# A change to a kernel

A Trainium2 kernel in Tile for eight cores. Each change is traced through the code before it is run; then its result is given, and at the end why.

## The inputs

From the reference program:

~~~python
D_MODEL = 2048
BATCH = 1
SEQ = 256
DEPTH = 1
D_MIX = D_MODEL
RET_HEADS = 8
RET_DK = 128
RET_DV = 128
RET_QK_WIDTH = RET_HEADS * RET_DK
RET_WIDTH = RET_HEADS * RET_DV
RET_CHUNK = 128
SWA_HEADS = 16
SWA_KV_HEADS = 2
SWA_HEAD_DIM = 64
SWA_WIDTH = SWA_HEADS * SWA_HEAD_DIM
SWA_KV_WIDTH = SWA_KV_HEADS * SWA_HEAD_DIM
WINDOW = 128
MEM_LEN = 256
XA_HEADS = 4
XA_HEAD_DIM = D_MODEL // XA_HEADS
D_FF = 5632
ROPE_THETA = 10000.0
EPS = 1e-6
IN_SIZES = [RET_QK_WIDTH, RET_QK_WIDTH, RET_WIDTH, RET_WIDTH, SWA_WIDTH, SWA_KV_WIDTH, SWA_KV_WIDTH]
IN_COLS = sum(IN_SIZES)
IN_SPLITS = [int(v) for v in np.cumsum(IN_SIZES)[:-1]]
kernel_name = "hymba_retention_swa_macaron_block"
_drawn_inputs = setup_float32
def setup_float32(seed: int = 0) -> dict:
    key = jax.random.key(0)
    ks = jax.random.split(key, 24)
    f32 = jnp.float32
    L, D = DEPTH, D_MODEL
    def w(k, shape, fan_in):
        return jax.random.normal(k, shape, f32) * (fan_in ** -0.5)
    def gain(k, shape):
        return 1.0 + 0.02 * jax.random.normal(k, shape, f32)
    return {
        "x": jax.random.normal(ks[0], (BATCH, SEQ, D), f32),
        "mem": jax.random.normal(ks[1], (BATCH, MEM_LEN, D), f32),
        "ffn1_norm": gain(ks[2], (L, D)),
        "ffn1_w_gate": w(ks[3], (L, D, D_FF), D),
        "ffn1_w_up": w(ks[4], (L, D, D_FF), D),
        "ffn1_w_down": w(ks[5], (L, D_FF, D), D_FF),
        "mix_norm": gain(ks[6], (L, D)),
        "w_in": w(ks[7], (L, D, IN_COLS), D),
        "ret_gn_gain": gain(ks[8], (L, RET_WIDTH)),
        "swa_sinks": 0.5 * jax.random.normal(ks[9], (L, SWA_HEADS), f32),
        "w_out": w(ks[10], (L, D_MIX, D), D_MIX),
        "xa_norm": gain(ks[11], (L, D)),
        "mem_norm": gain(ks[12], (L, D)),
        "xa_wq": w(ks[13], (L, D, D), D),
        "xa_wkv": w(ks[14], (L, D, 2 * D), D),
        "xa_wo": w(ks[15], (L, D, D), D),
        "ffn2_norm": gain(ks[16], (L, D)),
        "ffn2_w_gate": w(ks[17], (L, D, D_FF), D),
        "ffn2_w_up": w(ks[18], (L, D, D_FF), D),
        "ffn2_w_down": w(ks[19], (L, D_FF, D), D_FF),
        "final_norm": gain(ks[20], (D,)),
    }
def setup_float32(seed=0):
    import zlib
    import numpy as np
    out = dict(_drawn_inputs(seed))
    spreads = {}
    factors = {'ffn1_norm': 5.414,
     'mix_norm': 3.41,
     'ret_gn_gain': 7.801,
     'swa_sinks': 62.656,
     'xa_norm': 8.0,
     'mem_norm': 8.0,
     'ffn2_norm': 7.964,
     'final_norm': 8.242}
    for name, (base, spread) in spreads.items():
        noise = np.random.default_rng([zlib.crc32(name.encode()), seed]).standard_normal(out[name].shape)
        drawn = base * np.exp(spread * noise) if base else spread * noise
        out[name] = __import__('jax').numpy.asarray(drawn.astype(out[name].dtype))
    for name, factor in factors.items():
        out[name] = (out[name] * factor).astype(out[name].dtype)
    return out
def setup_inputs():
    return {k: jnp.asarray(v).astype(jnp.bfloat16) for k, v in setup_float32(0).items()}
~~~

## The kernel

This version passes the check below. Parts that the changes do not touch are left out, as marked.

~~~python
import numpy as np
import ml_dtypes
from concourse import mybir
import concourse.bass as bass
from concourse.expressions import smin
from concourse.replica_groups import get_cc_xor_peer_info
G8 = [list(range(8))]
G2 = [[0, 1], [2, 3], [4, 5], [6, 7]]
BF = mybir.dt.bfloat16
F16 = mybir.dt.float16
F32 = mybir.dt.float32
AF = mybir.ActivationFunctionType
ALU = mybir.AluOpType
AX = mybir.AxisListType
ET = mybir.EngineType
EPS = 1e-6
DUMP = None
def input_shard_spec():
    A = ("core_a", "core_b", "hbm")
    return {
        "ffn1_w_gate": (None, None, A),
        "ffn1_w_up": (None, None, A),
        "ffn1_w_down": (None, A, None),
        "ffn2_w_gate": (None, None, A),
# ... lines 25 to 36 left out
def make_tables():
    d = np.arange(128)
    pos = np.arange(256, dtype=np.float32)
    def rope_tab(dim):
        inv = (10000.0 ** (-np.arange(0, dim, 2, dtype=np.float32) / dim)).astype(np.float32)
        ang = pos[None, :] * inv[:, None]
        c, s = np.cos(ang), np.sin(ang)
        cc = np.concatenate([c, c], 0)
        ss = np.concatenate([-s, s], 0)
        return np.tile(cc, (128 // dim, 1)), np.tile(ss, (128 // dim, 1))
# ... lines 47 to 79 left out
def kernel(tc, ins, outs):
# ... lines 81 to 88 left out
    def dump(name, ap):
        if DUMP is not None:
            DUMP(name, ap)
    SYNC = mybir.DependencyInfo(mybir.DependencyClass.Sync, mybir.DependencyReason.DATA)
    clk = dict(pe=0.0, dma=0.0, last=None)
    def mm(o, lhsT, rhs, start=True, stop=True):
        clk["pe"] += o.free_size() * (0.00052 if lhsT.dtype != F32 else 0.0021)
        clk["last"] = nc.tensor.matmul(o, lhsT, rhs, start=start, stop=stop)
    def tr(o, src, eye):
        clk["pe"] += 0.066
        clk["last"] = nc.tensor.transpose(o, src, eye)
    def xdma(us, pre=0.8, post=1.4):
        clk["dma"] = max(clk["dma"], clk["pe"] + pre) + us
        return clk["dma"] + post
# ... lines 103 to 108 left out
    ):
        def ps(dt=F32, n=512, name="ps"):
            return pp.tile([128, n], dt, name=name, tag="ps")
        def at(shape, dt, name, tag=None, bufs=None):
            return ap.tile(list(shape), dt, name=name, tag=tag or name, bufs=bufs)
        def big(name, shape, dt):
            return at(shape, dt, name, "big8", 3)
        def s4(name, shape, dt):
            return at(shape, dt, name, "s4", 7)
        def hg4(name):
            return at((128, 16, 128), F16, name, "hg4", 4)
        def two(name, shape, dt):
            return at(shape, dt, name, "two", 2)
        def one(name, shape=(128, 256), dt=F32):
            return at(shape, dt, name, "one", 6)
        def half(name, shape=(128, 128), dt=F32):
            return at(shape, dt, name, "half", 12)
        def qtr(name, shape=(128, 128), dt=F16):
            return at(shape, dt, name, "qtr", 6)
        def col(name, n=2):
            return at((128, n), F32, name, "col", 32)
        xtok = big("xtok", [128, 2, 2048], BF)
        xv = ins["x"][0].rearrange("(t p) n -> p t n", p=128)
        eyeb = at([128, 128], BF, "eyeb")
# ... lines 133 to 145 left out
        CROW = (0, 128, 320, 448, 576, 256)
        GOFF = (0, 128, 768, 896, 1024)
        UOFF = (1152, 1280, 384, 512, 640)
        SEGS = (("gate", 0, 320, 0), ("up", 256, 448, 320), ("gate", 320, 384, 768), ("up", 0, 256, 1152))
        def gu_tile(n):
            return [wp.tile([128, 4, 1408], BF, name=f"{n}_w{q}", tag="wgu", bufs=4) for q in range(4)]
        def gu_load(W, n, k0, kn, seg):
            nm, lo, wd, dst = SEGS[seg]
            v = ins[f"{n}_w_{nm}"][0].rearrange("(k p) n -> p k n", p=128)
            kk = k0 % 4
            return nc.sync.dma_start(out=W[k0 // 4][:, kk : kk + kn, dst : dst + wd], in_=v[:, k0 : k0 + kn, lo : lo + wd])
        def w8(name, shape=(128, 16, 256)):
            return wp.tile(list(shape), BF, name=name, tag="w8", bufs=7)
# ... lines 159 to 175 left out
        def later(us, f):
            loads.append((us, f))
# ... lines 178 to 185 left out
        def ld_win(s, kc):
            if kc == 0:
                win[s] = w8(f"win{s}")
            return nc.sync.dma_start(out=win[s][:, 8 * kc : 8 * kc + 8], in_=wiv[:, 8 * kc : 8 * kc + 8, bass.ds(segoff[s], 256)])
# ... lines 190 to 201 left out
        def ld(key, f):
            def go():
                late[key], ins_ = f()
                return ins_
            return go
        def ld_mtok():
            t = big("mtok", [128, 2, 2048], BF)
            return t, nc.sync.dma_start(out=t[:], in_=ins["mem"][0].rearrange("(t p) n -> p t n", p=128))
        def ld_wkv(i):
            t = w8(f"wkv{i}")
            return t, nc.sync.dma_start(out=t[:], in_=ins["xa_wkv"][0].rearrange("(k p) n -> p k n", p=128)[:, :, bass.ds(pid * 256 + 2048 * i, 256)])
        def ld_wout():
            t = w8("wout")
            return t, nc.sync.dma_start(out=t[:], in_=ins["w_out"][0].rearrange("(k p) n -> p k n", p=128))
        def ld_wq():
            t = w8("wq", (128, 8, 512))
            return t, nc.sync.dma_start(out=t[:], in_=ins["xa_wq"][0].rearrange("(k p) n -> p k n", p=128))
        wov = ins["xa_wo"][0].rearrange("(k p) (s m c) -> p k s m c", p=128, s=8, m=2)
        def ld_wo(k):
            late[f"wo{k}"] = True
            if k == 0:
                late["wo"] = w8("wo", (128, 4, 1024))
            return nc.sync.dma_start(out=late["wo"][:, k].rearrange("p (s c) -> p s c", s=8), in_=wov[:, k, :, bass.ds(mm_, 1), :].rearrange("p s m c -> p s (m c)"))
        def ld_gu2(q, sg):
            late[f"gu{q}{sg}"] = True
            if q == 0 and sg == 0:
                late["f2W"] = gu_tile("f2")
            return gu_load(late["f2W"], "ffn2", 4 * q, 4, sg)
        def ld_dn2(c):
            late[f"dn{c}"] = True
            if c % 2 == 0:
                late[f"f2d{c // 2}"] = w8(f"f2d{c // 2}", (128, 2, 8, 256))
            t = late[f"f2d{c // 2}"]
            v = ins["ffn2_w_down"][0].rearrange("(r x) n -> x r n", x=704)
            if c < 5:
                return nc.sync.dma_start(out=t[:, c % 2], in_=v[CROW[c] : CROW[c] + 128])
            return nc.sync.dma_start(out=t[0:64, 1], in_=v[256:320])
        def gu2(qs, sgs=range(4)):
            for q in qs:
                for sg in sgs:
                    later(1.2, lambda q=q, sg=sg: ld_gu2(q, sg))
        later(3.2, ld("wk", lambda: ld_wkv(0)))
        gu2((0, 1))
        later(3.2, ld("wv", lambda: ld_wkv(1)))
        later(3.2, ld("wq", ld_wq))
        later(3.2, ld("wout", ld_wout))
        gu2((2,))
        for k in range(4):
            later(1.6, lambda k=k: ld_wo(k))
        gu2((3,))
        for c in range(6):
            later(1.6, lambda c=c: ld_dn2(c))
        def pump(force=None):
            while loads and clk["dma"] < clk["pe"] + 2.0:
                us, f = loads.pop(0)
                before = set(late)
                i = f()
                tc.add_manual_dep(i.ins, clk["last"].ins.name, SYNC, reason="pace")
                clk["dma"] = max(clk["dma"], clk["pe"]) + us
                for key in set(late) - before:
                    avail[key] = clk["dma"] + 2.2
        eye16, prot, pswa, cmat = (t16[:, 128 * i : 128 * i + 128] for i in range(4))
        cosr, sinr, coss, sins = (t16[:, 512 + 256 * i : 768 + 256 * i] for i in range(4))
        ones32 = at([128, 128], F32, "ones32")
        nc.vector.memset(ones32[:], 1.0)
        onesb = at([128, 128], BF, "onesb")
        nc.vector.memset(onesb[:], 1.0)
        mhalf = at([128, 2], F32, "mhalf")
        nc.vector.memset(mhalf[:], -0.5)
        eye32 = at([128, 128], F32, "eye32")
        nc.vector.tensor_copy(eye32[:], eyeb[:])
        gT = at([128, 25], F32, "gT")
        gX = at([128, 16], F32, "gX")
        g_own = {n: gT[:, 16 + 2 * i : 18 + 2 * i] for i, n in enumerate(("mix", "xa", "ffn2", "final"))}
        hgn = at([128, 1], F32, "hgn")
        sinkb = at([128, 2], F32, "sinkb")
        def rstd_col(ssum, name, n=1, scale=1.0 / 2048):
            ms = col(name + "_ms", n)
            nc.vector.tensor_scalar(ms[:], ssum, scale, EPS, ALU.mult, ALU.add)
            r = col(name, n)
            nc.gpsimd.tensor_tensor(r[:], ms[:], mhalf[:, 0:n], ALU.pow)
            return r
        def diag(c, name):
            dg = half(name + "_dg")
            nc.vector.tensor_scalar(dg[:], eye32[:], c, None, ALU.mult)
            return dg
        def spread(cols, name):
            pb = ps()
            for i, c in enumerate(cols):
                mm(pb[:, i * 128 : i * 128 + 128], ones32[:], diag(c, name)[:])
            return pb
        def rho_bc(rho, name):
            pb = spread([rho[:]], name)
            o = half(name + "_bc")
            nc.vector.tensor_copy(o[:], pb[:, 0:128])
            return o
        def tok_ssq(tok, t, name):
            ssq = col(name + "_ssq", 1)
            junk = s4("junk", [128, 2048], BF)
            nc.scalar.activation(junk[:], tok[:, t], AF.Square, accum_out=ssq[:])
            return ssq
        hgx, rx, h0 = [None, None], [None, None], [None, None]
        rhox, sx, isx = [None, None], [None, None], [None, None]
        def x_transposes(T):
            hx = hg4(f"hgx{T}")
            for q in range(2):
                pt = ps(BF, 1024)
                for k in range(8):
                    tr(pt[:, k * 128 : k * 128 + 128], xtok[:, T, (8 * q + k) * 128 : (8 * q + k) * 128 + 128], eyeb[:])
                if q == 0:
                    nc.vector.tensor_tensor(hx[:, 0:8, :], pt[:].rearrange("p (k t) -> p k t", k=8), gX[:, 0:8, None].to_broadcast([128, 8, 128]), ALU.mult)
                else:
                    for k in range(8, 16):
                        nc.scalar.activation(hx[:, k, :], pt[:, (k - 8) * 128 : (k - 7) * 128], AF.Copy, scale=gX[:, k : k + 1])
            hgx[T] = hx
        def x_stats(T):
            r = rstd_col(tok_ssq(xtok, T, "x")[:], f"rsx{T}")
            s = col("sxc", 1)
            nc.vector.tensor_scalar(s[:], r[:], 1.0, None, ALU.min)
            ri = col("rmsx", 1)
            nc.vector.reciprocal(ri[:], r[:])
            isx[T] = at([128, 1], F32, f"isx{T}")
            nc.vector.tensor_scalar(isx[T][:], ri[:], 1.0, None, ALU.max)
            rx[T] = (r, s)
            xo = half("xown", (128, 256), BF)
            nc.vector.tensor_copy(xo[:], xtok[:, T, bass.ds(pid * 256, 256)])
            h0[T] = xo
# ... lines 329 to 341 left out
        GROUPS = ((0, 1), (2, 3), (4, 5))
        def ffn_mm(pt, W, hg, gi, k):
            Wk = W[k // 4][:, k % 4]
            st, sp_ = k == 0, k == 15
            if gi < 2:
                a, b = GROUPS[gi]
                offs = (GOFF[a], GOFF[b], UOFF[a], UOFF[b])
            else:
                offs = (GOFF[4], UOFF[4], 256)
            for i, o in enumerate(offs):
                mm(pt[:, i * 128 : i * 128 + 128], Wk[:, o : o + 128], hg[:, k, :], start=(st and i == 0), stop=(sp_ and i == len(offs) - 1))
        def glu(pt, gi, rho):
            n = 2 if gi < 2 else 1
            def part(g, u, rg, ru, shape, dst):
                sl = slice(0, shape[0])
                gs = one("gs")
                us = half("us", (128, 256), F16)
                th = half("th", (128, 256), F16)
                w = half("w", (128, 256), F16)
                v = lambda t: t[sl, 0 : 128 * n].rearrange("p (a b) -> p a b", a=n)
                nc.vector.tensor_tensor(v(gs), g.rearrange("p (a b) -> p a b", a=n), rg, ALU.mult)
                nc.scalar.activation(th[sl, 0 : 128 * n], gs[sl, 0 : 128 * n], AF.Tanh, scale=0.5)
                nc.vector.tensor_tensor(v(us), u.rearrange("p (a b) -> p a b", a=n), ru, ALU.mult)
                nc.vector.scalar_tensor_tensor(w[sl, 0 : 128 * n], th[sl, 0 : 128 * n], 1.0, gs[sl, 0 : 128 * n], ALU.add, ALU.mult)
                nc.vector.tensor_tensor(dst, w[sl, 0 : 128 * n], us[sl, 0 : 128 * n], ALU.mult)
            hl = half(f"hid{gi}", (128, 256), F16)
            bc = lambda lo, hi, m: rho[lo:hi, None, :].to_broadcast([hi - lo, m, 128])
            if gi < 2:
                part(pt[:, 0:256], pt[:, 256:512], bc(0, 128, 2), bc(0, 128, 2), (128, 256), hl[:])
            else:
                part(pt[:, 0:128], pt[:, 128:256], bc(0, 128, 1), bc(0, 128, 1), (128, 128), hl[:, 0:128])
                part(pt[0:64, 256:384], pt[64:128, 256:384], bc(0, 64, 1), bc(64, 128, 1), (64, 128), hl[0:64, 128:256])
            return hl
        def residual(po, h, name, factor):
            hn = at([128, 2, 128], F32, name, "hs", 4)
            nc.vector.scalar_tensor_tensor(hn[:].rearrange("p b t -> p (b t)"), po, factor, h[:].rearrange("p b t -> p (b t)"), ALU.mult, ALU.add)
            return hn
        def gather(pairs, us, stream):
            with tc.collective(replica_groups=G8, shared_outs=[d for d, _ in pairs], sems=len(pairs), stream=stream) as cc:
                for i, (d, s_) in enumerate(pairs):
                    inc = cc.remote_dma_broadcast_einops(d, s_, remote_sem=cc.sems[i], repeat="R p f -> S p R f")
                    cc.wait_inc(cc.sems[i], inc, acquire=[d])
            return xdma(us)
        def alltoall(dst, src, us, stream):
            with tc.collective(replica_groups=G8, shared_outs=[dst], sems=1, stream=stream) as cc:
                inc = cc.remote_dma_broadcast_einops(dst, src, remote_sem=cc.sems[0], rearrange="R p S f -> S p R f")
                cc.wait_inc(cc.sems[0], inc, acquire=[dst])
            return xdma(us)
        def norm_send(h, gain, name, T):
            hg = hg4("hg_" + name)
            loc = half("hgloc", (128, 2, 128), F16)
            for b in range(2):
                nc.vector.scalar_tensor_tensor(loc[:, b], h[:, b], gain[:, b : b + 1], sx[T][:], ALU.mult, ALU.mult)
            at_ = gather([(hg[:].rearrange("p (r b) t -> p r (b t)", b=2), loc[:].rearrange("p b t -> p (b t)"))], 1.5, T)
            return hg, at_
        def square(h):
            sq = half("sq", (128, 2, 128), BF)
            nc.scalar.activation(sq[:], h[:], AF.Square)
            return sq
        def ssq_send(sq, T):
            pr_ = ps()
            for b in range(2):
                mm(pr_[0:1, 0:128], onesb[:, 0:1], sq[:, b], start=(b == 0), stop=(b == 1))
            row = half("ssrow", (1, 128))
            nc.vector.tensor_copy(row[:], pr_[0:1, 0:128])
            rows = half("ssr", (8, 128))
            with tc.collective(replica_groups=G8, shared_outs=[rows[:]], sems=1, stream=2 + T) as cc:
                inc2 = cc.remote_dma_broadcast_einops(rows[:], row[:], remote_sem=cc.sems[0], repeat="R p f -> S (R p) f")
                cc.wait_inc(cc.sems[0], inc2, acquire=[rows[:]])
            return rows
        def ssq_done(rows, name, T=None):
            pc = ps()
            mm(pc[:, 0:1], rows[:], ones32[0:8, 0:1])
            r = rstd_col(pc[:, 0:1], "rs_" + name)
            if T is None:
                return r
            rho = col("rho_" + name, 1)
            nc.vector.tensor_tensor(rho[:], r[:], isx[T][:], ALU.mult)
            return rho
        pg = ps(BF, 1024)
        tr(pg[:, 0:16], growx[:], eyeb[0:16, 0:16])
        nc.vector.tensor_copy(gX[:], pg[:, 0:16])
        x_transposes(0)
        fp = [[ps(name="fps") for _ in range(3)] for _ in range(2)]
        for k in range(4):
            for gi in range(3):
                ffn_mm(fp[0][gi], f1W, hgx[0], gi, k)
        x_transposes(1)
        pg = ps(BF, 1024)
        tr(pg[:, 0:25], grow[:], eyeb[0:25, 0:25])
        x_stats(0)
        x_stats(1)
        nc.vector.tensor_copy(gT[:], pg[:, 0:25])
        nc.vector.tensor_scalar(hgn[:], gT[:, 24:25], 0.5, None, ALU.mult)
        pk = ps()
        mm(pk[:, 0:2], onesb[0:1, :], sinkr[:])
        nc.vector.tensor_copy(sinkb[:], pk[:, 0:2])
        for k in range(4, 8):
# ... lines 440 to 444 left out
        for k in range(8, 16):
# ... lines 446 to 448 left out
            if k >= 14:
                x_spread(k - 14)
        clk["dma"] = clk["pe"] + 1.0
        shared = {}
        class Task:
            def __init__(self, gen, prio):
                self.gen, self.prio, self.ready, self.after = gen, prio, clk["pe"], ()
        done = set()
        def swa(T):
# ... lines 458 to 461 left out
            SQ, SKV = shared["SQ", T], shared["SKV", T]
# ... lines 463 to 521 left out
        def rope(direct, rotated, cosT, sinT, name):
            t1, t2 = one("t1"), one("t2")
            nc.vector.tensor_tensor(v2(t2[:]), v2(rotated), bc2(sinT), ALU.mult)
            nc.vector.tensor_tensor(v2(t1[:]), v2(direct), bc2(cosT), ALU.mult)
            dst = at([128, 2, 128], F16, name)
            nc.vector.tensor_tensor(dst[:].rearrange("p a b -> p (a b)"), t1[:], t2[:], ALU.add)
            return dst
        def ret(T):
# ... lines 530 to 532 left out
            QK, VG = shared["QK", T], shared["VG", T]
# ... lines 534 to 573 left out
        def exchange(T, raw0, raw12):
            sq_, skv_ = qtr("SQ"), half("SKV", (128, 2, 128), F16)
            qk_, vg_ = half("QK", (128, 2, 128), F16), half("VG", (128, 2, 128), F16)
            with tc.collective(replica_groups=G8, alternate_barrier_sems=True, stream=4 + T, shared_outs=[sq_[:], skv_[:], qk_[:], vg_[:]], sems=2) as cc:
                for arm in tc.SwitchCoreId([ET.Pool], n=128):
                    m = arm.logical % 2
                    for x in (1, 0):
                        to = get_cc_xor_peer_info(arm.logical, x)
                        b = m ^ x
                        def send(dst, src, sem):
                            cc.remote_dma(dst, src, remote_sem=sem, pid=to.peer_pid, routing_id=to.peer_routing_id, dma_engine_mask=to.peer_dma_mask)
                        if m == 0:
                            send(sq_[:], raw0[:, b], cc.sems[0])
                            send(qk_[:], raw12[:, b], cc.sems[1])
                        else:
                            send(skv_[:], raw0[:], cc.sems[0])
                            send(vg_[:], raw12[:, b], cc.sems[1])
                cc.wait_inc(cc.sems[0], 32, acquire=[sq_[:], skv_[:]])
                cc.wait_inc(cc.sems[1], 32, acquire=[qk_[:], vg_[:]])
            at_ = xdma(0.5, 1.0, 2.0)
            shared["SQ", T], shared["SKV", T], shared["QK", T], shared["VG", T] = sq_, skv_, qk_, vg_
        def chain(T):
# ... lines 596 to 601 left out
            hl = [glu(fp[T][gi], gi, rhox[T]) for gi in range(3)]
            yield 3.2 if T == 0 else 1.5
            xs = s4("dxs", [128, 16, 128], F16)
            xr = s4("dxr", [128, 8, 256], F16)
            for q in range(4):
                po = ps(name="po")
                for c in range(6):
                    np_ = 128 if c < 5 else 64
                    for j in range(4):
                        n = (4 * q + j) * 128
                        w = f1d[c // 2][0:np_, c % 2, n : n + 128]
                        mm(po[:, j * 128 : j * 128 + 128], w, hl[c // 2][0:np_, (c % 2) * 128 : (c % 2) * 128 + 128], start=(c == 0 and j == 0), stop=(c == 5 and j == 3))
                dst = xs[:, 4 * q : 4 * q + 4].rearrange("p a b -> p (a b)")
                if q % 2 == 0:
                    nc.vector.tensor_scalar(dst, po[:], 0.25, None, ALU.mult)
                else:
                    nc.scalar.activation(dst, po[:], AF.Copy, scale=0.25)
                if q < 3:
                    yield 0.0
            yield -alltoall(xr[:], xs[:].rearrange("p (s b) t -> p s (b t)", b=2), 1.5, T)
            po = ps(name="po")
            for r in range(8):
                mm(po[:, 0:256], eye16b, xr[:, r], start=(r == 0), stop=(r == 7))
            h1 = residual(po[:, 0:256], h0[T], "h1", 1.0)
            hg1, at_ = norm_send(h1, g_own["mix"], "n1", T)
            sq = square(h1)
            yield 1.3
            rows = ssq_send(sq, T)
            yield -max(at_, clk["pe"] + 2.5)
            pa, pbk = ps(), ps()
            raw0 = half("raw0", (128, 2, 128), F16)
            raw12 = one("raw12", (128, 2, 2, 128), F16)
            for b in range(2):
                for k in range(16):
                    mm(pa[:, b * 128 : b * 128 + 128], win[0][:, k, b * 128 : b * 128 + 128], hg1[:, k, :], start=(k == 0), stop=(k == 15))
            nc.scalar.activation(raw0[:].rearrange("p b t -> p (b t)"), pa[:, 0:256], AF.Copy)
            yield 0.0
            rho = ssq_done(rows, "n1", T)
            for s in range(2):
                for b in range(2):
                    i = 2 * b + s
                    for k in range(16):
                        mm(pbk[:, i * 128 : i * 128 + 128], win[1 + s][:, k, b * 128 : b * 128 + 128], hg1[:, k, :], start=(k == 0), stop=(k == 15))
                if s == 0:
                    yield 0.0
            nc.scalar.activation(raw12[:].rearrange("p b s t -> p (b s t)"), pbk[:], AF.Copy)
            exchange(T, raw0, raw12)
            at_ = xdma(0.0, 1.0, 2.0)
            rb = rho_bc(rho, "rho1")
            tabs = []
            for i, src in enumerate((coss, sins, cosr, sinr)):
                tb = at([128, 128], F32, f"rtab{i}")
                nc.vector.tensor_tensor(tb[:], src[:, T * 128 : T * 128 + 128], rb[:], ALU.mult)
                tabs.append(tb)
            shared["rho", T], shared["rb", T], shared["tabs", T] = rho, rb, tabs
            yield -at_
            yield [(swa(T), 2 * T), (ret(T), 2 * T)]
            yield "wout"
            wout = late["wout"]
            po = ps(name="po")
            for i, (m, s) in enumerate(((shared["mret", T], 0), (shared["mswa", T], 1))):
                for r in range(8):
                    for b in range(2):
                        mm(po[:, b * 128 : b * 128 + 128], wout[:, s * 8 + r, b * 128 : b * 128 + 128], m[:, r], start=(i == 0 and r == 0 and b == 0), stop=(i == 1 and r == 7 and b == 1))
            h2 = residual(po[:, 0:256], h1, "h2", 1.0)
            hg2, at_ = norm_send(h2, g_own["xa"], "n2", T)
            sq = square(h2)
            yield 1.3
            rows = ssq_send(sq, T)
            yield -max(at_, clk["pe"] + 2.5)
            yield "Bl"
            Af, Bl = shared["Af"], shared["Bl"]
            rho = ssq_done(rows, "n2", T)
            rhoc = col("rhoc", 1)
            nc.vector.tensor_scalar(rhoc[:], rho[:], 512.0 ** -0.5, None, ALU.mult)
            sc = ps()
            for k in range(16):
                mm(sc[:, 0:256], hg2[:, k], Af[:, k], start=(k == 0), stop=(k == 15))
            mx = col("xmx", 1)
            nc.vector.tensor_reduce(mx[:], sc[:, 0:256], AX.X, ALU.max)
            nmx = col("xnmx", 1)
            nc.vector.scalar_tensor_tensor(nmx[:], mx[:], -1.0, rhoc[:], ALU.mult, ALU.mult)
            pe = one("xpe")
            ls = col("xls", 1)
            nc.scalar.activation(pe[:], sc[:, 0:256], AF.Exp, bias=nmx[:], scale=rhoc[:], accum_out=ls[:])
            rl = col("xrl", 1)
            nc.vector.reciprocal(rl[:], ls[:])
            pn = half("xpn", (128, 256), F16)
            nc.vector.tensor_scalar(pn[:], pe[:], rl[:], None, ALU.mult)
            yield 2.3
            ptp = ps(F16, 1024)
            for mb in range(2):
                tr(ptp[:, mb * 128 : mb * 128 + 128], pn[:, mb * 128 : mb * 128 + 128], eye16)
            pT = half("xpT", (128, 2, 128), F16)
            nc.vector.tensor_copy(pT[:].rearrange("p a b -> p (a b)"), ptp[:, 0:256])
            yield 0.6
            xs = two("xs", [128, 8, 128], BF)
            xr = two("xr", [128, 8, 128], BF)
            for q in range(2):
                pt = ps()
                for j in range(4):
                    S = 4 * q + j
                    for mb in range(2):
                        mm(pt[:, j * 128 : j * 128 + 128], Bl[:, mb, S * 128 : S * 128 + 128], pT[:, mb], start=(mb == 0), stop=(mb == 1))
                dst = xs[:, 4 * q : 4 * q + 4].rearrange("p a b -> p (a b)")
                if q == 0:
                    nc.vector.tensor_copy(dst, pt[:])
                else:
                    nc.scalar.activation(dst, pt[:], AF.Copy)
            yield -alltoall(xr[:], xs[:], 0.8, T)
            po = ps(name="po")
            for b in range(2):
                for hh in range(4):
                    mm(po[:, b * 128 : b * 128 + 128], eyeb[:], xr[:, 2 * hh + b], start=(hh == 0), stop=(hh == 3))
            h3 = residual(po[:, 0:256], h2, "h3", 1.0)
            hg3, at_ = norm_send(h3, g_own["ffn2"], "n3", T)
            sq = square(h3)
            yield 1.3
            rows = ssq_send(sq, T)
            yield -max(at_, clk["pe"] + 2.5)
            yield "gu33"
            f2W = late["f2W"]
            hida = []
            for gi in range(3):
                pt = ps(name="fps")
                for k in range(16):
                    ffn_mm(pt, f2W, hg3, gi, k)
                    if k == 7:
                        if gi == 0:
                            rho = ssq_done(rows, "n3", T)
                        yield 0.0
                if gi == 0:
                    rb = rho_bc(rho, "rho3")
                hl = glu(pt, gi, rb)
                hd = s4(f"hida{gi}", [128, 8, 256], F16)
                if gi < 2:
                    gather([(hd[:], hl[:])], 1.5, T if gi == 0 else 2 + T)
                else:
                    at_ = gather([(hd[:, :, 0:128], hl[:, 0:128]), (hd[0:64, :, 128:256], hl[0:64, 128:256])], 1.1, T) + 2.0
                hida.append(hd)
                if gi < 2:
                    yield 0.0
            yield -at_
            yield "dn5"
            po = ps(name="po")
            for c in range(6):
                for r in range(8):
                    for b in range(2):
                        np_ = 128 if c < 5 else 64
                        wsrc = late[f"f2d{c // 2}"][0:np_, c % 2, r, b * 128 : b * 128 + 128]
                        rhs = hida[c // 2][0:np_, r, (c % 2) * 128 : (c % 2) * 128 + 128]
                        mm(po[:, b * 128 : b * 128 + 128], wsrc, rhs, start=(c == 0 and r == 0 and b == 0), stop=(c == 5 and r == 7 and b == 1))
                if c < 5:
                    yield 0.0
            h4 = residual(po[:, 0:256], h3, "h4", 0.25)
            yall = s4(f"yall{T}", [128, 8, 256], BF)
            sq = square(h4)
            hgf = one("hgf", (128, 2, 128))
            for b in range(2):
                nc.vector.tensor_scalar(hgf[:, b], h4[:, b], g_own["final"][:, b : b + 1], None, ALU.mult)
            nc.vector.memset(yall[:], 0.0)
            yield 0.8
            rows = ssq_send(sq, T)
            yt = ps()
            for b in range(2):
                tr(yt[:, b * 128 : b * 128 + 128], hgf[:, b], eye32[:])
            yield 2.0
            rsf = ssq_done(rows, "n4")
            yl = half("yl", (128, 256), BF)
            nc.vector.tensor_scalar(yl[:], yt[:, 0:256], rsf[:], None, ALU.mult)
            with tc.collective(replica_groups=G8, alternate_barrier_sems=True, stream=4 + T, shared_outs=[yall[:]], sems=1) as cc:
                for arm in tc.SwitchCoreId([ET.Pool], n=128):
                    r = arm.logical % 8
                    to = get_cc_xor_peer_info(arm.logical, r)
                    cc.remote_dma(yall[:, r], yl[:], remote_sem=cc.sems[0], pid=to.peer_pid, routing_id=to.peer_routing_id, dma_engine_mask=to.peer_dma_mask)
                    if r == 0:
                        total = sum(bin(get_cc_xor_peer_info(arm.logical + q, q).peer_dma_mask).count("1") for q in range(8))
                        cc.wait_inc(cc.sems[0], total, acquire=[yall[:]])
            nc.sync.dma_start(out=out[0, T * 128 : T * 128 + 128, :], in_=yall[:].rearrange("p r c -> p (r c)"))
            yield 0.0
        def memory():
            mtok = late["mtok"]
            hgm = big("hgm", [128, 16, 256], F16)
            rsm = []
            for t in range(2):
                parts = col("m_parts", 4)
                for q in range(4):
                    junk = one("mjunk", (128, 512), BF)
                    nc.scalar.activation(junk[:], mtok[:, t, 512 * q : 512 * q + 512], AF.Square, accum_out=parts[:, q : q + 1])
                    yield 0.7
                ssq = col("m_ssq", 1)
                nc.vector.tensor_reduce(ssq[:], parts[:], AX.X, ALU.add)
                rsm.append(rstd_col(ssq[:], f"rsm{t}"))
            yield 1.0
            pbm = spread([r[:] for r in rsm], "m")
            rsmb = one("rsmb")
            nc.vector.tensor_copy(rsmb[:], pbm[:, 0:256])
            for q in range(8):
                pt = ps(BF, 1024)
                for k in range(2):
                    for t in range(2):
                        tr(pt[:, (2 * k + t) * 128 : (2 * k + t) * 128 + 128], mtok[:, t, (2 * q + k) * 128 : (2 * q + k) * 128 + 128], eyeb[:])
                for k in range(2):
                    nc.vector.scalar_tensor_tensor(hgm[:, 2 * q + k, :], pt[:, 256 * k : 256 * k + 256], gT[:, 2 * q + k : 2 * q + k + 1], rsmb[:], ALU.mult, ALU.mult)
                yield 0.5
            kvl = two("kvl", [128, 2, 2, 256], F16)
            kvf = s4("kvf", [128, 2, 4, 256], F16)
            for i, key in enumerate(("wk", "wv")):
                yield key
                pt = ps()
                for b in range(2):
                    for k8 in range(0, 16, 8):
                        for k in range(k8, k8 + 8):
                            mm(pt[:, b * 256 : b * 256 + 256], late[key][:, k, b * 128 : b * 128 + 128], hgm[:, k, :], start=(k == 0), stop=(k == 15))
                        yield 0.0
                nc.scalar.activation(kvl[:, i].rearrange("p b t -> p (b t)"), pt[:], AF.Copy)
            kv_at = pair_exchange(kvf, [kvl[:, 0], kvl[:, 1]], lambda m, i: kvf[:, i, 2 * m : 2 * m + 2])
            yield "wq"
            wqT = big("wqT", [128, 4, 1024], BF)
            for e in range(4):
                pt = ps(BF, 1024)
                for k in range(8):
                    tr(pt[:, k * 128 : k * 128 + 128], late["wq"][:, k, e * 128 : e * 128 + 128], eyeb[:])
                nc.vector.tensor_copy(wqT[:, e, 0:512], pt[:, 0:512])
                nc.scalar.activation(wqT[:, e, 512:1024], pt[:, 512:1024], AF.Copy)
                yield 0.3
            yield -kv_at
            Al = s4("Al", [128, 8, 256], F16)
            Af = big("Af", [128, 16, 256], F16)
            for k2 in range(4):
                pt = ps()
                for kk in range(2):
                    k = 2 * k2 + kk
                    for e in range(4):
                        mm(pt[:, kk * 256 : kk * 256 + 256], wqT[:, e, k * 128 : k * 128 + 128], kvf[:, 0, e], start=(e == 0), stop=(e == 3))
                nc.scalar.activation(Al[:, 2 * k2 : 2 * k2 + 2].rearrange("p a b -> p (a b)"), pt[:], AF.Copy)
                yield 0.0
            af_at = pair_exchange(Af, [Al[:]], lambda m, i: Af[:, 8 * m : 8 * m + 8])
            yield "wo3"
            Bl = s4("Bl", [128, 2, 1024], F16)
            for mb in range(2):
                for nb in range(2):
# ... lines 844 to 850 left out
        def pair_exchange(dst, locs, slot):
            with tc.collective(replica_groups=G8, alternate_barrier_sems=True, stream=6, shared_outs=[dst[:]], sems=1) as cc:
                for arm in tc.SwitchCoreId([ET.Pool], n=128):
                    m = arm.logical % 2
                    for x in (1, 0):
                        to = get_cc_xor_peer_info(arm.logical, x)
                        for i, l in enumerate(locs):
                            cc.remote_dma(slot(m, i), l, remote_sem=cc.sems[0], pid=to.peer_pid, routing_id=to.peer_routing_id, dma_engine_mask=to.peer_dma_mask)
                cc.wait_inc(cc.sems[0], 32 * len(locs), acquire=[dst[:]])
            return xdma(1.5, 1.0, 2.0)
        eye16b = eyeb[:]
        class Task:
            def __init__(self, gen, prio, parent=None, need=None):
                self.gen, self.prio, self.parent, self.need = gen, prio, parent, need
                self.name = gen.__name__
                self.ready, self.kids = clk["pe"], 0
        def has_mtok():
            return clk["pe"] >= avail.get("mtok", 1e9)
# ... lines 869 to 900 left out
~~~

## The check

Each version is built for the chip and then run in the instruction-level simulator with its race detector on. The run must end, and the outputs must be finite and agree with the reference within bounds. A version can fail by a data race, a semaphore race, a deadlock, NaN or inf, wrong values, a read of memory that it has not written, or a refusal by the build. The simulator fills memory that was never written with NaN and refuses most reads of bytes that still belong to an earlier tile. Tile gives a tile its slot at its first write; tiles of one tag take their slots in the order in which the code first writes them, while other ready work may be reordered; a deadlock over slots is found when the kernel is built. The race detector takes semaphore waits and drains, with what follows from them, as order. Queue order serves between TensorE's matmuls and transposes, except in the row-tile case below; on another engine it does not order a compute instruction's write after an earlier compute instruction's read, whatever the distance. It also counts as data races, when nothing orders them, two engines on one PSUM bank and 32-partition quadrant, reads included; two matmuls from different row tiles of one tiling mode into one bank and quadrant; and two Pool instructions in which different Q7 cores both read or both write the same 16 partitions, the cores being counted from each operand's start partition. A wait on an engine's compute instruction covers its earlier compute instructions. Most reads of SBUF or PSUM bytes last written under another tensor's name are refused, padding included.

## Change 1, to the kernel above

~~~diff
--- before.py
+++ after.py
@@ -245,10 +245,9 @@
         later(3.2, ld("wv", lambda: ld_wkv(1)))
         later(3.2, ld("wq", ld_wq))
         later(3.2, ld("wout", ld_wout))
-        gu2((2,))
         for k in range(4):
             later(1.6, lambda k=k: ld_wo(k))
-        gu2((3,))
+        gu2((2, 3))
         for c in range(6):
             later(1.6, lambda c=c: ld_dn2(c))
         def pump(force=None):
@@ -387,34 +386,34 @@
                 inc = cc.remote_dma_broadcast_einops(dst, src, remote_sem=cc.sems[0], rearrange="R p S f -> S p R f")
                 cc.wait_inc(cc.sems[0], inc, acquire=[dst])
             return xdma(us)
-        def norm_send(h, gain, name, T):
-            hg = hg4("hg_" + name)
+        def norm_loc(h, gain, T):
             loc = half("hgloc", (128, 2, 128), F16)
             for b in range(2):
                 nc.vector.scalar_tensor_tensor(loc[:, b], h[:, b], gain[:, b : b + 1], sx[T][:], ALU.mult, ALU.mult)
-            at_ = gather([(hg[:].rearrange("p (r b) t -> p r (b t)", b=2), loc[:].rearrange("p b t -> p (b t)"))], 1.5, T)
-            return hg, at_
-        def square(h):
-            sq = half("sq", (128, 2, 128), BF)
-            nc.scalar.activation(sq[:], h[:], AF.Square)
-            return sq
-        def ssq_send(sq, T):
+            return loc, square(h)
+        def norm_send(loc, sq, name, T):
+            hg = hg4("hg_" + name)
             pr_ = ps()
             for b in range(2):
                 mm(pr_[0:1, 0:128], onesb[:, 0:1], sq[:, b], start=(b == 0), stop=(b == 1))
             row = half("ssrow", (1, 128))
             nc.vector.tensor_copy(row[:], pr_[0:1, 0:128])
             rows = half("ssr", (8, 128))
-            with tc.collective(replica_groups=G8, shared_outs=[rows[:]], sems=1, stream=2 + T) as cc:
-                inc2 = cc.remote_dma_broadcast_einops(rows[:], row[:], remote_sem=cc.sems[0], repeat="R p f -> S (R p) f")
-                cc.wait_inc(cc.sems[0], inc2, acquire=[rows[:]])
-            return rows
-        def ssq_done(rows, name, T=None):
+            with tc.collective(replica_groups=G8, shared_outs=[hg[:], rows[:]], sems=2, stream=T) as cc:
+                d = hg[:].rearrange("p (r b) t -> p r (b t)", b=2)
+                inc = cc.remote_dma_broadcast_einops(d, loc[:].rearrange("p b t -> p (b t)"), remote_sem=cc.sems[0], repeat="R p f -> S p R f")
+                inc2 = cc.remote_dma_broadcast_einops(rows[:], row[:], remote_sem=cc.sems[1], repeat="R p f -> S (R p) f")
+                cc.wait_inc(cc.sems[0], inc, acquire=[hg[:]])
+                cc.wait_inc(cc.sems[1], inc2, acquire=[rows[:]])
+            return hg, rows, xdma(1.5, 0.3, 1.4)
+        def square(h):
+            sq = half("sq", (128, 2, 128), BF)
+            nc.scalar.activation(sq[:], h[:], AF.Square)
+            return sq
+        def ssq_done(rows, name, T):
             pc = ps()
             mm(pc[:, 0:1], rows[:], ones32[0:8, 0:1])
             r = rstd_col(pc[:, 0:1], "rs_" + name)
-            if T is None:
-                return r
             rho = col("rho_" + name, 1)
             nc.vector.tensor_tensor(rho[:], r[:], isx[T][:], ALU.mult)
             return rho
@@ -623,11 +622,10 @@
             for r in range(8):
                 mm(po[:, 0:256], eye16b, xr[:, r], start=(r == 0), stop=(r == 7))
             h1 = residual(po[:, 0:256], h0[T], "h1", 1.0)
-            hg1, at_ = norm_send(h1, g_own["mix"], "n1", T)
-            sq = square(h1)
+            loc, sq = norm_loc(h1, g_own["mix"], T)
             yield 1.3
-            rows = ssq_send(sq, T)
-            yield -max(at_, clk["pe"] + 2.5)
+            hg1, rows, at_ = norm_send(loc, sq, "n1", T)
+            yield -at_
             pa, pbk = ps(), ps()
             raw0 = half("raw0", (128, 2, 128), F16)
             raw12 = one("raw12", (128, 2, 2, 128), F16)
@@ -664,19 +662,19 @@
                     for b in range(2):
                         mm(po[:, b * 128 : b * 128 + 128], wout[:, s * 8 + r, b * 128 : b * 128 + 128], m[:, r], start=(i == 0 and r == 0 and b == 0), stop=(i == 1 and r == 7 and b == 1))
             h2 = residual(po[:, 0:256], h1, "h2", 1.0)
-            hg2, at_ = norm_send(h2, g_own["xa"], "n2", T)
-            sq = square(h2)
+            loc, sq = norm_loc(h2, g_own["xa"], T)
             yield 1.3
-            rows = ssq_send(sq, T)
-            yield -max(at_, clk["pe"] + 2.5)
+            hg2, rows, at_ = norm_send(loc, sq, "n2", T)
+            yield -at_
             yield "Bl"
             Af, Bl = shared["Af"], shared["Bl"]
-            rho = ssq_done(rows, "n2", T)
-            rhoc = col("rhoc", 1)
-            nc.vector.tensor_scalar(rhoc[:], rho[:], 512.0 ** -0.5, None, ALU.mult)
             sc = ps()
             for k in range(16):
                 mm(sc[:, 0:256], hg2[:, k], Af[:, k], start=(k == 0), stop=(k == 15))
+                if k == 11:
+                    rho = ssq_done(rows, "n2", T)
+                    rhoc = col("rhoc", 1)
+                    nc.vector.tensor_scalar(rhoc[:], rho[:], 512.0 ** -0.5, None, ALU.mult)
             mx = col("xmx", 1)
             nc.vector.tensor_reduce(mx[:], sc[:, 0:256], AX.X, ALU.max)
             nmx = col("xnmx", 1)
@@ -714,11 +712,10 @@
                 for hh in range(4):
                     mm(po[:, b * 128 : b * 128 + 128], eyeb[:], xr[:, 2 * hh + b], start=(hh == 0), stop=(hh == 3))
             h3 = residual(po[:, 0:256], h2, "h3", 1.0)
-            hg3, at_ = norm_send(h3, g_own["ffn2"], "n3", T)
-            sq = square(h3)
+            loc, sq = norm_loc(h3, g_own["ffn2"], T)
             yield 1.3
-            rows = ssq_send(sq, T)
-            yield -max(at_, clk["pe"] + 2.5)
+            hg3, rows, at_ = norm_send(loc, sq, "n3", T)
+            yield -at_
             yield "gu33"
             f2W = late["f2W"]
             hida = []
@@ -754,21 +751,19 @@
                 if c < 5:
                     yield 0.0
             h4 = residual(po[:, 0:256], h3, "h4", 0.25)
-            yall = s4(f"yall{T}", [128, 8, 256], BF)
-            sq = square(h4)
-            hgf = one("hgf", (128, 2, 128))
+            yall = big(f"yall{T}", [128, 8, 258], F16)
+            nc.gpsimd.memset(yall[:], 0.0)
+            loc, sq = norm_loc(h4, g_own["final"], T)
+            yield 0.8
+            yt = ps(F16, 1024)
             for b in range(2):
-                nc.vector.tensor_scalar(hgf[:, b], h4[:, b], g_own["final"][:, b : b + 1], None, ALU.mult)
-            nc.vector.memset(yall[:], 0.0)
-            yield 0.8
-            rows = ssq_send(sq, T)
-            yt = ps()
+                tr(yt[:, b * 128 : b * 128 + 128], loc[:, b], eye16)
+            yl = one("yl", (128, 258), F16)
+            nc.vector.tensor_copy(yl[:, 0:256], yt[:, 0:256])
+            pc = ps()
             for b in range(2):
-                tr(yt[:, b * 128 : b * 128 + 128], hgf[:, b], eye32[:])
-            yield 2.0
-            rsf = ssq_done(rows, "n4")
-            yl = half("yl", (128, 256), BF)
-            nc.vector.tensor_scalar(yl[:], yt[:, 0:256], rsf[:], None, ALU.mult)
+                mm(pc[:, 0:1], sq[:, b], onesb[:, 0:1], start=(b == 0), stop=(b == 1))
+            nc.vector.tensor_copy(yl[:, 256:258].bitcast(F32), pc[:, 0:1])
             with tc.collective(replica_groups=G8, alternate_barrier_sems=True, stream=4 + T, shared_outs=[yall[:]], sems=1) as cc:
                 for arm in tc.SwitchCoreId([ET.Pool], n=128):
                     r = arm.logical % 8
@@ -777,33 +772,50 @@
                     if r == 0:
                         total = sum(bin(get_cc_xor_peer_info(arm.logical + q, q).peer_dma_mask).count("1") for q in range(8))
                         cc.wait_inc(cc.sems[0], total, acquire=[yall[:]])
-            nc.sync.dma_start(out=out[0, T * 128 : T * 128 + 128, :], in_=yall[:].rearrange("p r c -> p (r c)"))
+            ssf = col("ssf", 1)
+            nc.vector.tensor_reduce(ssf[:], yall[:, :, 256:258].bitcast(F32).rearrange("p r o -> p (r o)"), AX.X, ALU.add)
+            rsf = rstd_col(ssf[:], "rs_n4")
+            rho = col("rho_n4", 1)
+            nc.vector.tensor_tensor(rho[:], rsf[:], isx[T][:], ALU.mult)
+            yo = s4(f"yo{T}", [128, 8, 256], BF)
+            for i, eng in enumerate((nc.sync, nc.scalar)):
+                nc.vector.tensor_scalar(yo[:, 4 * i : 4 * i + 4], yall[:, 4 * i : 4 * i + 4, 0:256], rho[:], None, ALU.mult)
+                eng.dma_start(out=out[0, T * 128 : T * 128 + 128, 1024 * i : 1024 * i + 1024], in_=yo[:, 4 * i : 4 * i + 4].rearrange("p r c -> p (r c)"))
             yield 0.0
         def memory():
             mtok = late["mtok"]
             hgm = big("hgm", [128, 16, 256], F16)
-            rsm = []
+            parts = [col(f"m_parts{t}", 4) for t in range(2)]
+            for q in range(4):
+                sl = slice(512 * q, 512 * q + 512)
+                ja = one("mjunka", (128, 512), BF)
+                nc.scalar.activation(ja[:], mtok[:, 0, sl], AF.Square, accum_out=parts[0][:, q : q + 1])
+                jv = one("mjunkv", (128, 512), BF)
+                nc.vector.scalar_tensor_tensor(jv[:], mtok[:, 1, sl], 1.0, mtok[:, 1, sl], ALU.mult, ALU.mult, accum_out=parts[1][:, q : q + 1])
+                if q % 2 == 1:
+                    yield 1.2
+            dg = []
             for t in range(2):
-                parts = col("m_parts", 4)
-                for q in range(4):
-                    junk = one("mjunk", (128, 512), BF)
-                    nc.scalar.activation(junk[:], mtok[:, t, 512 * q : 512 * q + 512], AF.Square, accum_out=parts[:, q : q + 1])
-                    yield 0.7
                 ssq = col("m_ssq", 1)
-                nc.vector.tensor_reduce(ssq[:], parts[:], AX.X, ALU.add)
-                rsm.append(rstd_col(ssq[:], f"rsm{t}"))
-            yield 1.0
-            pbm = spread([r[:] for r in rsm], "m")
-            rsmb = one("rsmb")
-            nc.vector.tensor_copy(rsmb[:], pbm[:, 0:256])
+                nc.vector.tensor_reduce(ssq[:], parts[t][:], AX.X, ALU.add)
+                r = rstd_col(ssq[:], f"rsm{t}")
+                d = half(f"m_dg{t}", (128, 128), F16)
+                nc.vector.tensor_scalar(d[:], eye32[:], r[:], None, ALU.mult)
+                dg.append(d)
+            yield 2.0
             for q in range(8):
-                pt = ps(BF, 1024)
+                pt = ps()
                 for k in range(2):
                     for t in range(2):
-                        tr(pt[:, (2 * k + t) * 128 : (2 * k + t) * 128 + 128], mtok[:, t, (2 * q + k) * 128 : (2 * q + k) * 128 + 128], eyeb[:])
-                for k in range(2):
-                    nc.vector.scalar_tensor_tensor(hgm[:, 2 * q + k, :], pt[:, 256 * k : 256 * k + 256], gT[:, 2 * q + k : 2 * q + k + 1], rsmb[:], ALU.mult, ALU.mult)
-                yield 0.5
+                        o = (2 * k + t) * 128
+                        mm(pt[:, o : o + 128], mtok[:, t, (2 * q + k) * 128 : (2 * q + k) * 128 + 128], dg[t][:], start=(k + t == 0), stop=(k + t == 2))
+                if q % 2 == 0:
+                    nc.vector.tensor_tensor(hgm[:, 2 * q : 2 * q + 2, :], pt[:].rearrange("p (k t) -> p k t", k=2), gT[:, 2 * q : 2 * q + 2, None].to_broadcast([128, 2, 256]), ALU.mult)
+                else:
+                    for k in range(2):
+                        nc.scalar.activation(hgm[:, 2 * q + k, :], pt[:, 256 * k : 256 * k + 256], AF.Copy, scale=gT[:, 2 * q + k : 2 * q + k + 1])
+                if q % 2 == 1:
+                    yield 0.6
             kvl = two("kvl", [128, 2, 2, 256], F16)
             kvf = s4("kvf", [128, 2, 4, 256], F16)
             for i, key in enumerate(("wk", "wv")):
~~~

### Trace

1. The diff, in order.
   - Load list: `gu2((2,))` moves behind the `wo` loads; tags `wgu` and `w8`.
   - `norm_loc` makes `loc` and `sq`. `norm_send` now broadcasts `hg` and `rows` in one collective, with two semaphores on stream T.
   - `ssq_done` loses its `T is None` branch.
   - The n1, n2 and n3 sites change; n2's statistic moves to `k == 11`.
   - Tail: `yall` becomes `big` F16 [128,8,258], `yl` becomes `one` F16 [128,258] carrying an fp32 sum, and `yo` and two output DMAs are added.
   - `memory`: the squares are split over ScalarE and VectorE, and diagonal matmuls replace transposes.

2. Loads. Does the new order break a slot order? Within `w8` the order is still wk, wv, wq, wout, wo, f2d0..2. Within `wgu` it is still q = 0,1,2,3. Only the interleaving of the two tags changes. `gu33` is still the last gate/up key and precedes `dn5`; `wo3` merely arrives sooner. `wo` needs slots released by the FFN1 down weights, the `win` tiles or `wk`, and none of those readers needs `f2W`. No cycle appears.

3. `norm_send`. For b = 0,1 the matmul sums `sq[:, b]` into `pr_[0:1, 0:128]`; VectorE copies it to `row`. `rows` gets eight rows of 128 fp32, 512 bytes per partition, which fits `half`. `hg` waits on `cc.sems[0]` for `inc`, `rows` on `cc.sems[1]` for `inc2`. Could one broadcast's increments satisfy the other's wait? The semaphores are distinct, so each count belongs to one transfer. This matches the Trainium skill's DMA page, which warns against transfers in flight sharing a semaphore. `square` is defined after `norm_loc` but called only when the generators run, so the name resolves.

4. n2. `sc` accumulates k = 0..15 in one bank; after k = 11 `ssq_done` writes its own `ps()` tile. Does its start flag clear `sc`'s bits? By the skill's PSUM page a first matmul clears only its own bank and quadrants, and two live PSUM tiles do not share a bank. `rhoc` is written before `nmx` and the Exp read it. Closed.

5. Tail layout. `yall` takes 8 × 258 × 2 = 4128 bytes; a `big8` slot holds 2 × 2048 × 2 = 8192. First writes in that tag, in printed lines: xtok, mtok, hgm, wqT, Af, yall0, yall1. With three slots, `yall` follows hgm and wqT, whose readers end inside `memory`, before any chain gets past "Bl". Even with Af live, room remains. `yl` takes 516 bytes of the 1024 in `one`; `yo` takes 4096, as the old `yall` did in `s4`.

6. Tail arithmetic. `loc` is h·gain·min(r,1); `tr` with `eye16` has F16 in and out, as `ptp` does. `pc[:, 0:1]` takes `sq[:, b]` as stationary, so tokens land on partitions: 256 squares summed per token. Byte 512 of `yl` is 4-byte aligned; in `yall`, column r's sum sits at 516r + 512, also aligned. The fp32 step is 129 with count 8. `tensor_reduce` gives the sum of 2048 squares, `rstd_col` divides by 2048, and `isx` undoes `sx`. The scaling agrees algebraically with the old `rsf` path.

7. Other cores. r = 0 sends to itself; r = 5 uses xor 5, so its peer is core 0 again, and r = 7 likewise. Only core 0 receives. On the others `yall` is the Pool memset: the sum is 0, rstd is 1e-6^-0.5 = 1000, and 1000 × 0 = 0, finite. Is core 0's memset ordered before remote arrivals? `yall[:]` is in `shared_outs`, so the local write is a tracked predecessor of the collective that admits peers. The memset is SBUF F16 on Pool, legal. Both output DMAs go from SP and ACT to disjoint halves of `out`, each after its own VectorE write.

8. Could F16 transport harm the fp32 bits? `remote_dma` has F16 on both sides, so no cast occurs. The low half of a sum can match an F16 NaN pattern, but no arithmetic instruction reads it as F16: the scaling reads `0:256`, the reduction reads `bitcast(F32)`. Only a checker inspecting DMA payloads by dtype could object, and the printed lines show no such checker. It remains a risk.

9. `memory` sums. For q = 0..3 ScalarE fills `parts[0][:, q]` and VectorE fills `parts[1][:, q]`; each tile has four columns, all written before `tensor_reduce`. `scalar_tensor_tensor` computes (m·1)·m with an fp32 accumulator. The Trainium skill does not say which operation the builder chooses for that form's accumulator; addition is the natural reading. Both junk tiles are 1024 bytes and released at once.

10. `memory` matmuls. At q = 0: columns 0, 128, 256, 384 of one bank, `start` only at (k,t) = (0,0), `stop` only at (1,1). The first clears the bank's bits; the others find their columns clear and overwrite, the idiom `ffn_mm` uses. Output is feature × token, mtok times r_t. At q = 3 and q = 7 ScalarE evacuates two blocks with `gT` columns 6,7 and 14,15; at even q VectorE reads [128,2,256] with a broadcast gain. Only one engine reads each bank, after the matmuls.

11. `half` slots. `m_dg0` and `m_dg1` now live across yields. Worst overlap at the GLUs: one `rhox`, six `hid`, three GLU temporaries and two diagonals make 12 against 12. Does that overlap happen? It needs the diagonals emitted before chain 1's GLU and chain 0's `hid` still unread. The GLUs come at the start of the chains, while the diagonals follow mtok's arrival and two 1.2 yields. The diagonals' own release needs only TensorE and `memory`. The opening lines of `chain` and the dispatcher are left out, so this count shows no failure.

12. Weighing. No certain fault was met. The riskiest new access is the fp32 sum inside the F16 payload; `yall[:, :, 256:258].bitcast(F32)` reads it back aligned and in its own type. Residual doubts are a NaN check on that payload, the accumulator form and the `half` count. The forecast is that the version passes.

Verdict before the run: it passes the check (chance of passing: 64 in 100).

### Result

The version produced NaN or inf.

~~~text
concourse.bass_interp.WorkerFailure: Worker process crashed during simulation: 3 (exit code 1), 4 (exit code 1), 5 (exit code 1), 6 (exit code 1), 7 (exit code 1), 8 (exit code 1)
Worker 3 raised bass_rust.NonfiniteError: yl_4250 has 2 nan elements, 0.006056201550387597%
(The other workers' errors are in this exception's `raised`, and on stderr.)
~~~

## Trying a fix

Step 8 named it as a risk: yl_4250 is the payload `yl`, and 0.006056 % is 2 of its 128 × 258 F16 elements, the `remote_dma` read. Worker 3's two NaNs are halves of fp32 sums. The transfer must name both sides as F32.

~~~diff
--- before.py
+++ after.py
@@ -769,5 +769,5 @@
                     r = arm.logical % 8
                     to = get_cc_xor_peer_info(arm.logical, r)
-                    cc.remote_dma(yall[:, r], yl[:], remote_sem=cc.sems[0], pid=to.peer_pid, routing_id=to.peer_routing_id, dma_engine_mask=to.peer_dma_mask)
+                    cc.remote_dma(yall[:, r].bitcast(F32), yl[:].bitcast(F32), remote_sem=cc.sems[0], pid=to.peer_pid, routing_id=to.peer_routing_id, dma_engine_mask=to.peer_dma_mask)
                     if r == 0:
                         total = sum(bin(get_cc_xor_peer_info(arm.logical + q, q).peer_dma_mask).count("1") for q in range(8))
~~~

The same 516 bytes move as 129 F32 words. The sum is read whole; an F16 pair gives a nonfinite F32 only if its high half has five exponent ones, itself nonfinite in F16. Slots and semaphore counts stay; row offsets of 258r elements become 129r words. The risks are a checker that goes by the tile's declared type, a bitcast refused for a remote operand, and faults later in the tail. Chance of passing: 77 in 100.

The patched version passed the check.

The run confirms that viewing both `remote_dma` operands as F32 removes the error; the patched version was not run on a chip. The patch only quiets the check: the same bytes move between the same cores, and nothing of the change is given up. The printed lines show no other such payload. "The transfer must name both sides as F32" is too strong: by the same reasoning any type under which every half or word is finite should do.

## Why change 1 failed

The check takes a value's type from the access that reads it, as the runs bear out: with both tiles still declared F16, changing the view in the `remote_dma` line alone was enough. Before the change, the sums travelled in `row` and `rows`, both F32, and `yl` carried only finite BF values.

On a chip the sums would arrive intact as fp32, so only the checker objects.

The trace in hindsight. Step 8 reached the cause and kept it as a risk, but leaned on a sentence that is true and beside the point: "The low half of a sum can match an F16 NaN pattern, but no arithmetic instruction reads it as F16". Its next sentence was the one to follow: a checker inspecting payloads by dtype could object, and the patched version, which differs only in the types of the `remote_dma` operands, agrees with that. That the printed lines show no such checker was no reason to rate the risk low, since the check lists NaN or inf as a failure of its own, beside the finite outputs.

The risk was never sized. An F16 NaN has an exponent of all ones and a nonzero mantissa: 2046 of 65,536 patterns, about 3 percent. If low halves are about uniform, 128 tokens give about four hits on each core, for each T. That makes failure very likely under such a check, not the residual doubt that step 12 weighs beside the `half` count and the accumulator form; step 12's forecast of a pass was false. Those two doubts stand unchanged in the patched version, so they did not fail this check in the simulator.

To carry over. When a change packs fp32 bits into a tile that is sent as F16, take the share of half-word patterns that are NaN or inf in F16 and multiply it by the number of values stored, because the simulator's NaN check judges the bytes by the type of the access. A finite fp32 value can be reported as NaN that way.
